# A change to a kernel

A Trainium2 kernel in Tile. Each change is traced through the code before it is run; then its result is given, and at the end why.

## The inputs

From the reference program:

~~~python
D_MODEL = 1024
BATCH = 1
SEQ = 256
DEPTH = 2
D_MIX = D_MODEL
D_LRU = 3 * D_MODEL // 8
D_RET = 3 * D_MODEL // 8
D_SSM = D_MIX - D_LRU - D_RET
LRU_HEADS = 6
LRU_BLOCK = D_LRU // LRU_HEADS
CONV_WIDTH = 4
LRU_C = 8.0
RET_HEADS = 6
RET_HEAD_DIM = D_RET // RET_HEADS
RET_CHUNK = 128
ROPE_BASE = 10000.0
SSM_GROUP = 16
SSM_GROUPS = D_SSM // SSM_GROUP
SSM_STATE = 64
D_FF = ((8 * D_MODEL // 3 + 255) // 256) * 256
N_IN = 2 * D_LRU + 4 * D_RET + D_SSM
SPLITS = (D_LRU, 2 * D_LRU, 2 * D_LRU + D_RET, 2 * D_LRU + 2 * D_RET,
          2 * D_LRU + 3 * D_RET, 2 * D_LRU + 4 * D_RET)
N_MOD = 9
DEEPNORM_ALPHA = (2.0 * DEPTH) ** 0.25
DEEPNORM_BETA = (8.0 * DEPTH) ** -0.25
MACARON_HALF = 0.5
LN_EPS = 1e-5
kernel_name = "hymba_style_lru_retention_s5_macaron_deepnorm"
F32 = jnp.float32
~~~

The reference program's inputs, by name, type and shape:

~~~text
x: float32 [1, 256, 1024]
c: float32 [1, 1024]
positions: int32 [1, 256]
ada_w: float32 [2, 1024, 9216]
ada_b: float32 [2, 9216]
ln_g: float32 [2, 3, 1024]
ln_b: float32 [2, 3, 1024]
ffn1_w1: float32 [2, 1024, 2816]
ffn1_w3: float32 [2, 1024, 2816]
ffn1_w2: float32 [2, 2816, 1024]
mix_w_in: float32 [2, 1024, 2560]
conv_w: float32 [2, 4, 384]
conv_b: float32 [2, 384]
lru_wa: float32 [2, 6, 64, 64]
lru_ba: float32 [2, 384]
lru_wx: float32 [2, 6, 64, 64]
lru_bx: float32 [2, 384]
lru_lam: float32 [2, 384]
ret_gn_g: float32 [2, 384]
ret_gn_b: float32 [2, 384]
ssm_lam_re: float32 [2, 16, 64]
ssm_lam_im: float32 [2, 16, 64]
ssm_log_step: float32 [2, 16]
ssm_b_re: float32 [2, 16, 64, 16]
ssm_b_im: float32 [2, 16, 64, 16]
ssm_c_re: float32 [2, 16, 16, 64]
ssm_c_im: float32 [2, 16, 16, 64]
ssm_d: float32 [2, 256]
ssm_w_glu: float32 [2, 256, 256]
ssm_b_glu: float32 [2, 256]
mix_w_out: float32 [2, 1024, 1024]
ffn2_w1: float32 [2, 1024, 2816]
ffn2_w3: float32 [2, 1024, 2816]
ffn2_w2: float32 [2, 2816, 1024]
~~~

## The kernel

This version passes the check below. Parts that the changes do not touch are left out, as marked.

~~~python
import math
from contextlib import ExitStack
import concourse.bass as bass
import concourse.tile as tile
from concourse import mybir
from concourse._compat import with_exitstack
F32 = mybir.dt.float32
F32R = mybir.dt.float32r
I32 = mybir.dt.int32
AF = mybir.ActivationFunctionType
ALU = mybir.AluOpType
PSUM = bass.MemoryType.PSUM
L, D, T, FF = 2, 1024, 256, 2816
KD = D // 128
H, DH, CH = 6, 64, 128
ALPHA = (2.0 * L) ** 0.25
EPS = 1e-5
MAGIC = 1.5 * 2.0 ** 23
TWO_PI = 2.0 * math.pi
PI_IN = 3.1415925
C_ID, C_MASK, C_QD, C_KD, C_INV, C_END = 0, 128, 896, 1280, 1286, 1318
R_LNG, R_LNB, R_CW, R_CB, R_BA, R_BX, R_LAM = 0, 24, 48, 60, 63, 66, 69
R_SD, R_BG, R_LR, R_LI, R_LS, R_C = 72, 74, 76, 84, 96, 104
def _cw_parts():
    import numpy as np
    parts, rest = [], TWO_PI
    for _ in range(3):
        m, e = math.frexp(rest)
        p = math.floor(m * 2 ** 11) / 2 ** 11 * 2.0 ** e
        parts.append(p)
        rest -= p
    parts.append(float(np.float32(rest)))
    return parts
CW = _cw_parts()
# ... lines 35 to 50 left out
FFN_SLOTS = 21
HB = 4
RB = 3
@with_exitstack
def trunk_kernel(ctx: ExitStack, tc: tile.TileContext, a: dict, cst: bass.AP, out: bass.AP):
    nc = tc.nc
    V, S, G, PE, SP = nc.vector, nc.scalar, nc.gpsimd, nc.tensor, nc.sync
    cp = ctx.enter_context(tc.tile_pool(name="cp", bufs=1))
    wp = ctx.enter_context(tc.tile_pool(name="wp", bufs=HB))
    s4 = ctx.enter_context(tc.tile_pool(name="s4", bufs=13))
    s2 = ctx.enter_context(tc.tile_pool(name="s2", bufs=12))
    sm = ctx.enter_context(tc.tile_pool(name="sm", bufs=8))
    pr = ctx.enter_context(tc.tile_pool(name="pr", bufs=4, space=PSUM))
    py = ctx.enter_context(tc.tile_pool(name="py", bufs=2, space=PSUM))
    dp = ctx.enter_context(tc.tile_pool(name="dp", bufs=1, space=bass.MemoryType.DRAM))
    def t4(shape, name, dt=F32):
        return s4.tile(shape, dt, tag="s4", name=name)
    def t2(shape, name, dt=F32):
        return s2.tile(shape, dt, tag="s2", name=name)
    def small(shape, name):
        return sm.tile(shape, F32, tag="sm", name=name)
    def tiny(shape, name):
        return sm.tile(shape, F32, tag="ti", name=name, bufs=10)
    def bank(name):
        return pr.tile([128, 512], F32, tag="r", name=name)
    def acc2(name):
        return py.tile([128, 1024], F32, tag="y", name=name)
    cs = cp.tile([128, C_END], F32, name="cs")
    ident = cs[:, C_ID:C_ID + 128]
    cond = cp.tile([128, KD], F32, name="cond")
    hpi = cp.tile([128, 1], F32, name="hpi")
    mhalf = cp.tile([128, 6], F32, name="mhalf")
    PT = cp.tile([128, L, 128], F32, name="PT")
    abT = cp.tile([128, L, 72], F32, name="abT")
    x_res = cp.tile([128, 2, D], F32, name="x_res")
    xTh = cp.tile([128, 2, KD, 128], F32R, name="xTh")
    xTl = cp.tile([128, 2, KD, 128], F32R, name="xTl")
    modFM = cp.tile([128, L, 12, KD], F32, name="modFM")
    SB = cp.tile([128, L, 3, 2, KD], F32, name="SB")
    rc = cp.tile([128, 2, 32], F32, name="rc")
    rs = cp.tile([128, 2, 2, 32], F32, name="rs")
    sp8 = cp.tile([128, 2, L, 3], F32, name="sp8")
    ssmq = cp.tile([128, L, 8, 3], F32, name="ssmq")
    cs8 = cp.tile([128, 2, L, 8, 8], F32, name="cs8")
    gates = cp.tile([128, 2, 3, 128], F32, name="gates")
    glu = cp.tile([128, 2, 256], F32, name="glu")
    gn = cp.tile([128, 2, 384], F32, name="gn")
    BT = cp.tile([128, 2, 2, 128], F32, name="BT")
    CT = cp.tile([128, 3, 8, 2, 16], F32, name="CT")
    gtd = {}
    def fm(l, row, n):
        return PT[:, l, row:row + n]
    def reduce_2pi(x, shape, nm, stages=2):
        k, kp = small(shape, nm + "k"), small(shape, nm + "p")
        for st in range(stages):
            u = 4096.0 if (stages == 2 and st == 0) else 1.0
            G.tensor_scalar(k, x, 1.0 / (TWO_PI * u), MAGIC, op0=ALU.mult, op1=ALU.add)
            G.tensor_scalar(k, k, MAGIC, None, op0=ALU.subtract)
            for p in CW:
                G.tensor_scalar(kp, k, -p * u, None, op0=ALU.mult)
                G.tensor_tensor(x, x, kp, op=ALU.add)
        G.tensor_scalar(x, x, PI_IN, -PI_IN, op0=ALU.min, op1=ALU.max)
    def cosine(dst, tmp, x):
        S.activation(tmp, x, AF.Abs)
        S.activation(dst, tmp, AF.Sin, bias=hpi, scale=-1.0)
    class Piece:
        def __init__(self, shape, src, nm, lo_eng):
            self.raw = wp.tile([128, 2048], F32, tag="raw", name=nm, bufs=RB)
            self.shape, self.nm, self.lo_eng = shape, nm, lo_eng
            n = shape[0] * shape[1]
            SP.dma_start(self.raw[:, :n].rearrange("p (k f) -> p k f", k=shape[0]), src)
        def convert(self):
            n = self.shape[0] * self.shape[1]
            hi = wp.tile([128, 2048], F32R, tag="wh", name=self.nm + "h")
            lo = wp.tile([128, 2048], F32R, tag="wl", name=self.nm + "l")
            S.copy(hi[:, :n], self.raw[:, :n])
            self.lo_eng.tensor_tensor(lo[:, :n], self.raw[:, :n], hi[:, :n].bitcast(F32), op=ALU.subtract)
            self.hi = hi[:, :n].rearrange("p (k f) -> p k f", k=self.shape[0])
            self.lo = lo[:, :n].rearrange("p (k f) -> p k f", k=self.shape[0])
    descs = []
    def add_desc(shape, src, nm, eng=None):
        descs.append((shape, src, nm, eng or V))
    def rows_k(w, r0, r1, c0, c1):
        return w[r0:r1, c0:c1].rearrange("(k p) f -> p k f", p=128)
    def ffn_descs(l, s):
        w1, w3, w2 = [a[f"ffn{1 if s == 0 else 2}_{n}"][l] for n in ("w1", "w3", "w2")]
        for c in range(5):
            for w, nm in ((w1, "w1"), (w3, "w3")):
                if l == s == 0 and (c == 0 or (c == 1 and nm == "w1")):
                    continue
                for h in range(2):
# ... lines 142 to 147 left out
        for w, nm in ((w1, "w1"), (w3, "w3")):
# ... lines 149 to 152 left out
    OUT_ORDER = [(0, 1), (6, 7), (2, 3), (4, 5)]
    def mixer_descs(l):
        win, wout = a["mix_w_in"][l], a["mix_w_out"][l]
        def cols(c0, nm, eng=None):
            add_desc([8, 256], rows_k(win, 0, D, c0, c0 + 256), f"{nm}{l}", eng)
# ... lines 158 to 170 left out
    st = {"next": 0, "live": 0}
    ready = []
    def load_next():
        ready.append(Piece(*descs[st["next"]]))
        st["next"] += 1
        st["live"] += 1
        return ready[-1]
    def pump():
        while st["live"] < HB and st["next"] < len(descs):
            load_next().convert()
    def take():
        if not ready:
            pump()
        return ready.pop(0)
    def release(n=1):
        st["live"] -= n
    evq, postq, finq, bgq, adaq, lateq = [], [], [], [], [], []
    rate = [0.0, 0.0]
    def run(q):
        items, q[:] = list(q), []
        for f in items:
            f()
    def set_bg(items, slots, wait=0):
        bgq.extend(items)
        rate[0] = len(bgq) / slots
        rate[1] = -wait * rate[0]
    def slot():
        run(evq)
        pump()
        rate[1] += rate[0]
        run(lateq)
        run(adaq)
        while rate[1] >= 1.0 and bgq:
            bgq.pop(0)()
            rate[1] -= 1.0
    def flush_bg():
        while bgq:
            bgq.pop(0)()
            run(adaq)
        run(adaq)
        run(lateq)
    def mm3(o, lh, ll, rh, rl, start, stop):
        PE.matmul(o, lh, rh, start=start, stop=False)
        PE.matmul(o, lh, rl, start=False, stop=False)
        PE.matmul(o, ll, rh, start=False, stop=stop)
    def add_cond(acc, raw, kk, first, on_v):
        ck = cond[:, kk:kk + 1]
        if first:
            S.activation(acc, raw, AF.Identity, scale=ck)
        elif on_v:
            V.scalar_tensor_tensor(out=acc, in0=raw, scalar=ck, in1=acc, op0=ALU.mult, op1=ALU.add)
        else:
            S.activation(raw, raw, AF.Identity, scale=ck)
            G.tensor_tensor(acc, acc, raw, op=ALU.add)
    def ada_vec(l, j, ring=False):
        box = {}
        def item(q):
            if ring:
                rr = wp.tile([128, 2048], F32, tag="raw", name=f"adar{l}_{j}_{q}", bufs=RB)
# ... lines 230 to 254 left out
        def join():
            G.tensor_tensor(box["a"], box["a"], box["g"], op=ALU.add)
            finq.append(fin)
        def fin():
            aa = box["a"]
            for h in range(2):
                ps = bank(f"adas{l}_{j}{h}")
                for k in range(4):
                    kk = 4 * h + k
                    PE.transpose(ps[:, k * 128:(k + 1) * 128], aa[:, kk * 128:(kk + 1) * 128], ident)
                V.tensor_reduce(modFM[:, l, j, 4 * h:4 * h + 4], ps.rearrange("p (k t) -> p k t", k=4),
                                axis=mybir.AxisListType.X, op=ALU.add)
            V.tensor_tensor(modFM[:, l, j, :], modFM[:, l, j, :], abT[:, l, 8 * j:8 * j + 8], op=ALU.add)
            if j % 3 == 2:
                finq.append(gate_row)
        def gate_row():
            pt = bank(f"gtt{l}_{j}")
            PE.transpose(pt[0:32, 0:128], modFM[:, l, j:j + 4, :].rearrange("p j k -> p (j k)"), ident)
            row = small([32, 128], f"gtr{l}_{j}")
            S.mul(row, pt[0:32, 0:128], 1.0 if j == 5 else 0.5)
            gtd[l, j // 3] = dp.tile([D], F32, name=f"gtd{l}_{j}")
            SP.dma_start(gtd[l, j // 3].rearrange("(k p) -> k p", p=128), row[0:8, :])
        return [lambda q=q: item(q) for q in range(4)]
    def ln_of(l, s):
        return (l, s - 1) if s else ((l - 1, 2) if l else None)
    def make_SB(l, s):
        sh, sc = modFM[:, l, 3 * s, :], modFM[:, l, 3 * s + 1, :]
        So, Bo = SB[:, l, s, 0, :], SB[:, l, s, 1, :]
        V.tensor_scalar(So, sc, 1.0, None, op0=ALU.add)
        prev = ln_of(l, s)
        if prev is None:
            V.tensor_copy(Bo, sh)
        else:
            pl, ps = prev
            V.tensor_tensor(Bo, So, fm(pl, R_LNB + 8 * ps, 8), op=ALU.mult)
            V.tensor_tensor(Bo, Bo, sh, op=ALU.add)
            V.tensor_tensor(So, So, fm(pl, R_LNG + 8 * ps, 8), op=ALU.mult)
# ... lines 292 to 307 left out
    def split_half(t, h, m):
        V.tensor_tensor(xTl[:, t, 4 * h:4 * h + 4, :], m, xTh[:, t, 4 * h:4 * h + 4, :].bitcast(F32), op=ALU.subtract)
    def to_features(l, s, t):
        pss = []
        for h in range(2):
            ps = bank(f"xt{l}{s}{t}{h}")
            for k in range(4):
                kk = 4 * h + k
                PE.transpose(ps[:, k * 128:(k + 1) * 128], x_res[:, t, kk * 128:(kk + 1) * 128], ident)
            pss.append(ps)
        ms = [scale_half(l, s, t, h, pss[h], (V, S)[h]) for h in range(2)]
        for h in range(2):
            split_half(t, h, ms[h])
    def bcast_row(src, nm):
        b = t4([128, D], nm)
        SP.dma_start(b, src.rearrange("(o f) -> o f", o=1).to_broadcast([128, D]))
        return b
    class End:
        def __init__(self, l, s, nxt):
            self.l, self.s, self.nxt = l, s, nxt
            self.gt = bcast_row(gtd[l, s], f"gt{l}{s}")
            self.g = bcast_row(a["ln_g"][l, s], f"lng{l}{s}")
            self.b = bcast_row(a["ln_b"][l, s], f"lnb{l}{s}")
        def norm(self, t, y):
            l, s = self.l, self.s
            xr = x_res[:, t, :]
            tm = t4([128, D], f"tm{l}{s}{t}")
            st_ = tiny([128, 2, 6], f"st{l}{s}{t}")
            V.tensor_tensor(tm, y, self.gt, op=ALU.mult)
            V.scalar_tensor_tensor(out=xr, in0=xr, scalar=ALPHA, in1=tm, op0=ALU.mult, op1=ALU.add)
            for h in range(2):
                V.bn_stats(st_[:, h, :], xr[:, h * 512:(h + 1) * 512])
            mv = tiny([128, 2], f"mv{l}{s}{t}")
            V.bn_aggr(mv, st_)
            rstd = tiny([128, 1], f"rstd{l}{s}{t}")
            V.tensor_scalar(mv[:, 1:2], mv[:, 1:2], EPS, None, op0=ALU.add)
            G.tensor_tensor(rstd, mv[:, 1:2], mhalf[:, 0:1], op=ALU.pow)
            nm = tiny([128, 1], f"nm{l}{s}{t}")
            V.scalar_tensor_tensor(out=nm, in0=mv[:, 0:1], scalar=-1.0, in1=rstd, op0=ALU.mult, op1=ALU.mult)
            V.tensor_scalar(xr[:, 0:512], xr[:, 0:512], mv[:, 0:1], rstd, op0=ALU.subtract, op1=ALU.mult)
            S.activation(xr[:, 512:1024], xr[:, 512:1024], AF.Identity, bias=nm, scale=rstd)
            if self.nxt is None:
                for h in range(2):
                    hs = slice(h * 512, (h + 1) * 512)
                    V.tensor_tensor(xr[:, hs], xr[:, hs], self.g[:, hs], op=ALU.mult)
                    V.tensor_tensor(xr[:, hs], xr[:, hs], self.b[:, hs], op=ALU.add)
                    SP.dma_start(out[0, t * 128:(t + 1) * 128, hs], xr[:, hs])
        def features(self, t):
            if self.nxt is None:
                return
            to_features(*self.nxt, t)
            xr = x_res[:, t, :]
            G.tensor_tensor(xr, xr, self.g, op=ALU.mult)
            G.tensor_tensor(xr, xr, self.b, op=ALU.add)
    def ffn(l, s, nxt, xT1, late, begin=None):
        widths = [512] * 5 + [256]
        y = []
        h1, h3, hb, sl, gT = {}, {}, {}, {}, {}
        def up(ps, t, p, ks, n):
            for k in ks:
                kk = k % p.hi.shape[1]
                mm3(ps[:, :n], xTh[:, t, k, :], xTl[:, t, k, :], p.hi[:, kk, :], p.lo[:, kk, :], k == 0, k == KD - 1)
        def silu(c, t):
            n = widths[c]
            sl[t] = t2([128, 512], f"sl{l}{s}{c}{t}")
            S.activation(sl[t][:, :n], h1[t][:, :n], AF.Silu)
        def gate(c, t):
            n = widths[c]
            g = sl[t]
            V.tensor_tensor(g[:, :n], h3[t][:, :n], g[:, :n], op=ALU.mult)
            postq.append(lambda: trans(c, t, g))
        def trans(c, t, g):
            n = widths[c]
            ps = bank(f"gp{l}{s}{c}{t}")
            for k in range(n // 128):
                PE.transpose(ps[:, k * 128:(k + 1) * 128], g[:, k * 128:(k + 1) * 128], ident)
            def evac():
                gh = t2([128, 512], f"gh{l}{s}{c}{t}", F32R)
                gl = t2([128, 512], f"gl{l}{s}{c}{t}", F32R)
                S.copy(gh[:, :n], ps[:, :n])
                V.tensor_tensor(gl[:, :n], ps[:, :n], gh[:, :n].bitcast(F32), op=ALU.subtract)
                gT[c, t] = (gh, gl)
            evq.append(evac)
        def down(c, t, p, i):
            gh, gl = gT[c, t]
            for kk in range(2):
                k = 2 * i + kk
                ks = slice(k * 128, (k + 1) * 128)
                for h in range(2):
                    hs = slice(h * 512, (h + 1) * 512)
                    mm3(y[t][:, hs], gh[:, ks], gl[:, ks], p.hi[:, kk, hs], p.lo[:, kk, hs],
                        c == 0 and k == 0, c == 5 and k == 1)
# ... lines 400 to 469 left out
        for t in range(2):
            if t:
                slot()
            h1[t] = bank(f"h1{l}{s}5{t}")
            up(h1[t], t, p[0], range(8), 256)
            h3[t] = bank(f"h3{l}{s}5{t}")
            up(h3[t], t, p[1], range(8), 256)
            run(postq)
            evq.append(lambda t=t: (silu(5, t), gate(5, t)))
            if t:
                release(2)
        slot()
        q = [take() for _ in range(2)]
        down(4, 0, q[0], 0)
        run(postq)
        run(evq)
        down(4, 0, q[1], 1)
# ... lines 487 to 499 left out
        release()
        end.norm(1, y[1])
        return lambda: end.features(1)
    def rotary_tables():
        posi = sm.tile([128, 2, 1], I32, tag="posi", name="posi", bufs=1)
        SP.dma_start(posi, a["positions"].rearrange("b (t p o) -> p (b t) o", p=128, o=1))
        posf = tiny([128, 2], "posf")
        ang, ca = small([128, 2, 32], "ang"), small([128, 2, 32], "ca")
        def angles():
            V.tensor_copy(posf, posi[:, :, 0])
            for t in range(2):
                V.tensor_scalar(ang[:, t, :], cs[:, C_INV:C_END], posf[:, t:t + 1], None, op0=ALU.mult)
            reduce_2pi(ang, [128, 2, 32], "ang")
            lateq.append(sines)
        def sines():
            cosine(rc, ca, ang)
            S.activation(rs[:, :, 1, :], ang, AF.Sin)
            S.mul(rs[:, :, 0, :], rs[:, :, 1, :], -1.0)
        lateq.append(angles)
    def lru_params():
        lam = PT[:, :, R_LAM:R_LAM + 3]
        nl, e, z, z2, p = [tiny([128, L, 3], f"lp{i}") for i in range(5)]
        G.tensor_scalar(nl, lam, -1.0, None, op0=ALU.mult)
        def exps():
            S.activation(e, lam, AF.Abs)
            S.activation(e, e, AF.Exp, scale=-1.0)
            lateq.append(series)
        def series():
            V.tensor_scalar(z, e, 2.0, None, op0=ALU.add)
            V.reciprocal(z, z)
            G.tensor_tensor(z, z, e, op=ALU.mult)
            G.tensor_tensor(z2, z, z, op=ALU.mult)
            G.tensor_scalar(p, z2, 1.0 / 17.0, None, op0=ALU.mult)
            for n in (15, 13, 11, 9, 7, 5, 3):
                G.tensor_scalar(p, p, 1.0 / n, None, op0=ALU.add)
                G.tensor_tensor(p, p, z2, op=ALU.mult)
            G.tensor_scalar(p, p, 1.0, 2.0, op0=ALU.add, op1=ALU.mult)
            G.tensor_tensor(p, p, z, op=ALU.mult)
            G.tensor_scalar(nl, nl, 0.0, None, op0=ALU.max)
            G.tensor_tensor(nl, nl, p, op=ALU.add)
            G.tensor_scalar(sp8[:, 0], nl, 8.0, None, op0=ALU.mult)
            G.tensor_scalar(sp8[:, 1], nl, -8.0, None, op0=ALU.mult)
        lateq.append(exps)
    def ssm_steps():
        lr, li = PT[:, :, R_LR:R_LR + 8], PT[:, :, R_LI:R_LI + 8]
        sh = [128, L, 8]
        mag, er, ei = ssmq[:, :, :, 0], ssmq[:, :, :, 1], ssmq[:, :, :, 2]
        box = {}
        def angles():
            dt, x, thv = tiny(sh, "sdt"), tiny(sh, "sx"), small(sh, "sth")
            S.activation(dt, PT[:, :, R_LS:R_LS + 8], AF.Exp)
            G.tensor_tensor(x, lr, dt, op=ALU.mult)
            G.tensor_tensor(thv, li, dt, op=ALU.mult)
            reduce_2pi(thv, sh, "sth")
            an, cav = small([128, L, 8, 8], "san"), small([128, L * 64], "sca")
            for n in range(8):
                G.tensor_scalar(an[:, :, :, n], thv, float(2 ** n), None, op0=ALU.mult)
            av = an.rearrange("p l j n -> p (l j n)")
            reduce_2pi(av, [128, L * 64], "san", stages=1)
            def sines():
                cosine(cs8[:, 0].rearrange("p l j n -> p (l j n)"), cav, av)
                S.activation(cs8[:, 1].rearrange("p l j n -> p (l j n)"), av, AF.Sin)
                S.activation(mag, x, AF.Exp)
                lateq.append(steps)
            lateq.append(lambda: lateq.append(sines))
        def steps():
            zr, zi, den, d2 = [tiny(sh, f"sz{i}") for i in range(4)]
            V.tensor_tensor(den, lr, lr, op=ALU.mult)
            V.tensor_tensor(d2, li, li, op=ALU.mult)
            V.tensor_tensor(den, den, d2, op=ALU.add)
            V.reciprocal(den, den)
            G.tensor_tensor(zr, mag, cs8[:, 0, :, :, 0], op=ALU.mult)
            G.tensor_tensor(zi, mag, cs8[:, 1, :, :, 0], op=ALU.mult)
            G.tensor_scalar(zr, zr, 1.0, None, op0=ALU.subtract)
            G.tensor_tensor(er, zr, lr, op=ALU.mult)
            G.tensor_tensor(d2, zi, li, op=ALU.mult)
            G.tensor_tensor(er, er, d2, op=ALU.add)
            G.tensor_tensor(er, er, den, op=ALU.mult)
            G.tensor_tensor(ei, zi, lr, op=ALU.mult)
            G.tensor_tensor(d2, zr, li, op=ALU.mult)
            G.tensor_tensor(ei, ei, d2, op=ALU.subtract)
            G.tensor_tensor(ei, ei, den, op=ALU.mult)
        angles()
    class MixParams:
        pass
    def mix_params(l, P):
        box = {}
        def load():
            for w, nm in enumerate(("lru_wa", "lru_wx")):
                for par in range(2):
                    SP.dma_start(gates[par * 64:par * 64 + 64, w, :, par * 64:par * 64 + 64],
                                 a[nm][l].rearrange("(j g) i o -> i j g o", g=2)[:, :, par, :])
            SP.dma_start(glu, a["ssm_w_glu"][l].rearrange("(k p) f -> p k f", p=128))
            for i, nm in enumerate(("ret_gn_g", "ret_gn_b")):
                SP.dma_start(gn[:, i, :], a[nm][l].rearrange("(o f) -> o f", o=1).to_broadcast([128, 384]))
            ld = t4([128, 3, 256], f"ldp{l}")
            wk = t4([128, 4, 256], f"wkp{l}")
            box["b"] = ld[:, 0, :].rearrange("p (i j h) -> p i j h", i=2, h=16)
            for i, nm in enumerate(("ssm_b_re", "ssm_b_im")):
                SP.dma_start(box["b"][:, i], a[nm][l].rearrange("(j g) s h -> (g s) j h", g=2))
            box["c"] = []
            for i, nm in enumerate(("ssm_c_re", "ssm_c_im")):
                cn = ld[:, 1 + i, :].rearrange("p (u d s) -> p u d s", u=2, d=2)
                src = a[nm][l].rearrange("(u g) h s -> (g h) u s", u=2)
                for d in range(2):
                    SP.dma_start(cn[:, :, d, :], src)
                box["c"].append(cn)
            box["E"] = [wk[:, i, :].rearrange("p (j g h) -> p j g h", g=2, h=16) for i in range(2)]
            box["p"] = [wk[:, 2 + i, :].rearrange("p (i j h) -> p i j h", i=2, h=16) for i in range(2)]
            for i in range(2):
                G.memset(box["E"][i], 0.0)
        def b_coef():
            bb = box["b"]
# ... lines 613 to 642 left out
        def table_start():
            P.tcs = [t4([128, 8, 128], f"tc{l}"), t4([128, 8, 128], f"ts{l}")]
            G.memset(P.tcs[0][:, :, 0:1], 1.0)
            G.memset(P.tcs[1][:, :, 0:1], 0.0)
# ... lines 647 to 660 left out
        def table_decay():
            mg = t4([128, 8, 128], f"mg{l}")
            G.tensor_copy(mg, ssmq[:, l, :, 0:1].to_broadcast([128, 8, 128]))
            G.memset(mg[:, :, 0:1], 0.0)
            P.mg = mg
            P.mag = ssmq[:, l, :, 0:1]
            P.e128 = (cs8[:, 0, l, :, 7:8], cs8[:, 1, l, :, 7:8])
        def t_a():
            table_start()
            for n in range(5):
                table_step(n)
        return [load, b_coef, t_a, lambda: table_step(5), lambda: table_step(6), table_decay]
    def mixer(l, P, nxt, xT1, bg1, bg2):
        qk = [t4([128, 12, 64], f"qk{l}{t}") for t in range(2)]
        zq = [None, None]
        def mm_t(o, t, p):
            for k in range(KD):
                mm3(o, xTh[:, t, k, :], xTl[:, t, k, :], p.hi[:, k, :], p.lo[:, k, :], k == 0, k == KD - 1)
        def mm_f(o, p, cc):
            w = slice(cc * 128, (cc + 1) * 128)
            for k in range(KD):
                mm3(o, p.hi[:, k, w], p.lo[:, k, w], xTh[:, :, k, :], xTl[:, :, k, :], k == 0, k == KD - 1)
        def rot(t, c):
            zc = zq[t][:, c * 384:c * 384 + 384].rearrange("p (h r i) -> p h r i", r=2, i=32)
            cb = rc[:, t, :].rearrange("p (a b i) -> p a b i", a=1, b=1).to_broadcast([128, 6, 2, 32])
            A = t2([128, 6, 2, 32], f"ra{l}{t}{c}")
            B = t2([128, 6, 2, 32], f"rb{l}{t}{c}")
            V.tensor_tensor(A, zc, cb, op=ALU.mult)
            for r in range(2):
                sb = rs[:, t, r, :].rearrange("p (a i) -> p a i", a=1).to_broadcast([128, 6, 32])
                V.tensor_tensor(B[:, :, r, :], zc[:, :, 1 - r, :], sb, op=ALU.mult)
            G.tensor_tensor(qk[t][:, 6 * c:6 * c + 6, :].rearrange("p h (r i) -> p h r i", r=2), A, B, op=ALU.add)
# ... lines 693 to 719 left out
        def lru_in(i):
            bl[i] = bank(f"bl{l}{i}")
            p = take()
            for cc in range(2):
                mm_f(bl[i][:, cc * 256:(cc + 1) * 256], p, cc)
            release()
        def conv(j):
            S.activation(uc[:, j, :], up[:, j, 0:256], AF.Identity, bias=fm(l, R_CB + j, 1), scale=fm(l, R_CW + j, 1))
            for k in range(1, 4):
                V.scalar_tensor_tensor(out=uc[:, j, :], in0=up[:, j, k:k + 256], scalar=fm(l, R_CW + 3 * k + j, 1),
                                       in1=uc[:, j, :], op0=ALU.mult, op1=ALU.add)
        bb = [None] * 8
        def bu_mm(*js):
            for j in js:
                bb[j] = bank(f"bu{l}{j}")
                rr = slice(32 * (j % 4), 32 * (j % 4) + 32)
                for i in range(2):
                    PE.matmul(bb[j][:, i * 256:i * 256 + 256], BT[rr, i, j // 4, :], us[rr, j // 4, :])
# ... lines 738 to 780 left out
        def zq1(i):
            mm_t(zq[1][:, i * 256:(i + 1) * 256], 1, p[i])
            release()
# ... lines 784 to 816 left out
        def ret_T(t):
            for w_, dst, nm in ((0, qT, "qT"), (1, kT, "kT")):
                tp = bank(f"qkt{l}{t}{w_}")
                for i in range(3):
                    PE.transpose(tp[:, i * 128:(i + 1) * 128],
                                 qk[t][:, 6 * w_ + 2 * i:6 * w_ + 2 * i + 2, :].rearrange("p h d -> p (h d)"), ident)
                dst[t] = t2([128, 384], f"{nm}{l}{t}")
                S.copy(dst[t], tp[:, 0:384])
                if t == 1 and w_ == 0:
                    V.tensor_tensor(qTd, tp[:, 0:384], cs[:, C_QD:C_KD], op=ALU.mult)
        def ret_scores(t):
            sc = acc2(f"sc{l}{t}")
            for h in range(H):
                ph = slice((h % 2) * 64, (h % 2) * 64 + 64)
                hc = slice((h // 2) * 128, (h // 2) * 128 + 128)
                sc0 = (h % 2) * 512 + (h // 2) * 128
                PE.matmul(sc[:, sc0:sc0 + 128], kT[t][ph, hc], qT[t][ph, hc])
            pm[t] = t4([128, 2, 384], f"pm{l}{t}")
            for rr in range(2):
                V.tensor_tensor(pm[t][:, rr, :], sc[:, rr * 512:rr * 512 + 384],
                                cs[:, C_MASK + rr * 384:C_MASK + rr * 384 + 384], op=ALU.mult)
# ... lines 838 to 858 left out
        av = t4([128, 3, 256], f"av{l}")
# ... lines 860 to 862 left out
        V.tensor_tensor(iu, iu, uc, op=ALU.mult)
        S.activation(uc, av, AF.Square)
        V.scalar_tensor_tensor(out=r, in0=uc, scalar=1.0, in1=r, op0=ALU.add, op1=ALU.mult)
# ... lines 866 to 884 left out
        V.tensor_tensor(iu, iu, r, op=ALU.mult)
# ... lines 886 to 888 left out
        V.tensor_tensor(hs, hs, gl, op=ALU.mult)
        def put(k0, nk, src, ts=range(2)):
            for t in ts:
                hi = xTh[:, t, k0:k0 + nk, :]
                sv = src[:, :, t * 128:(t + 1) * 128]
                S.copy(hi, sv)
                V.tensor_tensor(xTl[:, t, k0:k0 + nk, :], sv, hi.bitcast(F32), op=ALU.subtract)
# ... lines 896 to 905 left out
        def ret_out(t):
            o = bank(f"o{l}{t}")
            if t == 1:
                for i in range(3):
                    PE.matmul(o[:, i * 128:(i + 1) * 128], qTd[:, i * 128:(i + 1) * 128],
                              kv[:, i].rearrange("p r e -> p (r e)"), start=(i == 0), stop=False)
            for h in range(H):
                hd = slice(h * 64, (h + 1) * 64)
                PE.matmul(o[:, hd], pm[t][:, h % 2, (h // 2) * 128:(h // 2) * 128 + 128], vv[t][:, hd],
                          start=(t == 0), stop=(t == 0 or h == H - 1))
            ov[t] = o[:, 0:384].rearrange("p (h d) -> p h d", d=64)
# ... lines 917 to 929 left out
        def gn_b(t):
            dv, var = dvs[t], vars_[t]
            V.tensor_tensor(dv, dv, var.to_broadcast([128, 6, 64]), op=ALU.mult)
            dvf = dv.rearrange("p h d -> p (h d)")
            G.tensor_tensor(dvf, dvf, gn[:, 0, :], op=ALU.mult)
            G.tensor_tensor(dvf, dvf, gn[:, 1, :], op=ALU.add)
        def ret_put(t):
            dvf = dvs[t].rearrange("p h d -> p (h d)")
            tp = bank(f"yrt{l}{t}")
            for i in range(3):
                PE.transpose(tp[:, i * 128:(i + 1) * 128], dvf[:, i * 128:(i + 1) * 128], ident)
            hi = xTh[:, t, 3:6, :]
            tv = tp[:, 0:384].rearrange("p (k t) -> p k t", k=3)
            S.copy(hi, tv)
            V.tensor_tensor(xTl[:, t, 3:6, :], tv, hi.bitcast(F32), op=ALU.subtract)
# ... lines 945 to 971 left out
        V.tensor_tensor(sg, sg, ys, op=ALU.mult)
# ... lines 973 to 980 left out
        def outp(t, p, n, first, last):
            for i, k in enumerate(OUT_ORDER[n]):
                for h in range(2):
                    hs_ = slice(h * 512, (h + 1) * 512)
                    mm3(y[t][:, hs_], xTh[:, t, k, :], xTl[:, t, k, :], p.hi[:, i, hs_], p.lo[:, i, hs_],
                        first and i == 0, last and i == 1)
# ... lines 987 to 1006 left out
        end.norm(1, y[1])
        return lambda: end.features(1)
    row_tiles = {}
    def param_loads():
        r = row_tiles["r"] = t4([128, L, 128], "rows")
        ls = row_tiles["ls"] = tiny([128, L, 2, 1], "lsrow")
        G.memset(r, 0.0)
        todo = []
        for row, nm, n in ((R_LNG, "ln_g", 24), (R_LNB, "ln_b", 24), (R_CW, "conv_w", 12)):
            todo.append((r[row:row + n, :, :], a[nm].rearrange("l s (k p) -> (s k) l p", p=128)))
        for row, nm, n in ((R_CB, "conv_b", 3), (R_BA, "lru_ba", 3), (R_BX, "lru_bx", 3), (R_LAM, "lru_lam", 3),
                           (R_SD, "ssm_d", 2), (R_BG, "ssm_b_glu", 2)):
            todo.append((r[row:row + n, :, :], a[nm].rearrange("l (k p) -> k l p", p=128)))
        for row, nm in ((R_LR, "ssm_lam_re"), (R_LI, "ssm_lam_im")):
            todo.append((r[row:row + 8, :, :], a[nm].rearrange("l (j g) s -> j l (g s)", g=2)))
        todo.append((ls[R_LS:R_LS + 8], a["ssm_log_step"].rearrange("l (j g o) -> j l g o", g=2, o=1)))
        return [lambda o=o, i=i: SP.dma_start(o, i) for o, i in todo]
    def param_transposes():
        r, ls = row_tiles["r"], row_tiles["ls"]
        V.tensor_copy(r[R_LS:R_LS + 8].rearrange("j l (g s) -> j l g s", g=2),
                      ls[R_LS:R_LS + 8].to_broadcast([8, L, 2, 64]))
        pt = bank("pt")
        for l in range(L):
            PE.transpose(pt[:, l * 128:(l + 1) * 128], r[:, l, :], ident)
        S.copy(PT.rearrange("p l r -> p (l r)"), pt[:, 0:L * 128])
    def ada_bias_load():
        r = row_tiles["a"] = t4([128, L, 128], "arows")
        G.memset(r, 0.0)
        SP.dma_start(r[0:72, :, :], a["ada_b"].rearrange("l (k p) -> k l p", p=128))
    def ada_bias_transpose():
        pt = bank("pta")
        for l in range(L):
            PE.transpose(pt[:, l * 128:(l + 1) * 128], row_tiles["a"][:, l, :], ident)
        S.copy(abT, pt[:, 0:L * 128].rearrange("p (l r) -> p l r", l=L)[:, :, 0:72])
    SECTIONS = [(0, 2), (2, 2), (4, 2), (6, 2)]
    G_SHARE = [4, 5, 5, 5]
    class StartPiece:
        def __init__(self, nm, nk, srcs):
            self.nm, self.nk = nm, nk
            self.raw = wp.tile([128, 2048], F32, tag="raw", name=nm, bufs=RB)
            self.hi = wp.tile([128, 2048], F32R, tag="wh", name=nm + "h")
            self.lo = wp.tile([128, 2048], F32R, tag="wl", name=nm + "l")
            for i, src in enumerate(srcs):
                SP.dma_start(self.part(self.raw, i), src)
        def part(self, x, i):
            n = self.nk * 512
            return x[:, i * n:(i + 1) * n].rearrange("p (k f) -> p k f", k=self.nk)
        def convert(self, i, eng):
            raw, hi, lo = [self.part(x, i) for x in (self.raw, self.hi, self.lo)]
            S.copy(hi, raw)
            eng.tensor_tensor(lo, raw, hi.bitcast(F32), op=ALU.subtract)
    def begin(hs):
        w1, w3 = a["ffn1_w1"][0], a["ffn1_w3"][0]
        cfm = tiny([128, KD, 1], "cfm")
        SP.dma_start(cfm, a["c"].rearrange("b (k p o) -> p (b k) o", p=128, o=1))
        SP.dma_start(ident, cst[:, C_ID:C_ID + 128])
        ada_bias_load()
        G.memset(mhalf, -0.5)
        G.memset(hpi, math.pi / 2)
        cth = tiny([128, KD], "cth")
        S.activation(cth, cfm[:, :, 0], AF.Tanh, scale=0.5)
        V.scalar_tensor_tensor(out=cond, in0=cth, scalar=1.0, in1=cfm[:, :, 0], op0=ALU.add, op1=ALU.mult)
        V.tensor_scalar(cond, cond, 0.5, None, op0=ALU.mult)
        xs = [t4([128, D], f"xs{t}") for t in range(2)]
        secs, params = [], param_loads()
        def load_section(n):
            k0, nk = SECTIONS[n]
            f0, f1 = k0 * 128, (k0 + nk) * 128
            raws = []
            for j in range(2):
                for q in range(2):
                    raw = t4([128, 4, f1 - f0], f"adaf{n}{j}{q}")
                    SP.dma_start(raw, rows_k(a["ada_w"][0], q * 512, q * 512 + 512, j * D + f0, j * D + f1))
                    raws += [raw[:, k, :] for k in range(4)]
                    if n and params:
                        params.pop(0)()
            if n == 0:
                for t in range(2):
                    SP.dma_start(x_res[:, t, :], a["x"][0, t * 128:(t + 1) * 128, :])
            p0 = StartPiece(f"ws{n}0", nk, [rows_k(w, f0, f1, 0, 512) for w in (w1, w3)])
            p1 = StartPiece(f"ws{n}1", nk, [rows_k(w1, f0, f1, 512, 1024)])
# ... lines 1088 to 1090 left out
        def ada_g(n):
            raws, _, _, _, acg = secs[n]
            for kk in range(G_SHARE[n]):
                add_cond(acg, raws[kk], kk, kk == 0, False)
# ... lines 1095 to 1097 left out
        for n, (k0, nk) in enumerate(SECTIONS):
            nf = nk * 128
            raws, p0, p1, acc, acg = secs[n]
            if n + 1 < len(SECTIONS):
                load_section(n + 1)
            todo = [[(0, kk) for kk in range(G_SHARE[n], 8)], [(1, kk) for kk in range(8)]]
            while todo[0] or todo[1]:
                for c in todo[:1] if n == 0 and todo[0] else todo:
                    if c:
                        j, kk = c.pop(0)
                        if kk == (0 if j else G_SHARE[n]):
                            V.tensor_scalar(acc[:, j, :], raws[8 * j + kk], cond[:, kk:kk + 1], None, op0=ALU.mult)
# ... lines 1110 to 1114 left out
            def x_trans(t):
                xt.append(acc2(f"xt{t}"))
                for k in range(KD):
                    PE.transpose(xt[t][:, k * 128:(k + 1) * 128], x_res[:, t, k * 128:(k + 1) * 128], ident)
            if n == 0:
                x_trans(0)
                S.copy(xs[0], xt[0])
                ps = bank("adas0")
            else:
                ps = acc2(f"adas{n}")
            for j in range(2):
                for k in range(nk):
                    src = acg if j == 0 and G_SHARE[n] == 8 else acc[:, j, :]
                    PE.transpose(ps[:, (j * nk + k) * 128:(j * nk + k + 1) * 128], src[:, k * 128:(k + 1) * 128], ident)
            if n == 0:
                x_trans(1)
            else:
                products(2, 1)
            p0.convert(0, G)
            if 0 < n < len(SECTIONS) - 1:
                ada_g(n + 1)
            if n == 0:
                S.copy(xs[1], xt[1])
                ha = acc2("h1001")
                hs[2].update({t: ha[:, t * 512:(t + 1) * 512] for t in range(2)})
                hs[0].update({t: bank(f"h1000{t}") for t in range(2)})
                hs[1].update({t: bank(f"h3000{t}") for t in range(2)})
            mo = modFM[:, 0, 0:2, k0:k0 + nk]
            V.tensor_reduce(mo, ps[:, 0:2 * nf].rearrange("p (j k t) -> p j k t", j=2, k=nk),
                            axis=mybir.AxisListType.X, op=ALU.add)
            V.tensor_tensor(mo, mo, abT[:, 0, 0:16].rearrange("p (j k) -> p j k", j=2)[:, :, k0:k0 + nk], op=ALU.add)
            V.tensor_scalar(SB[:, 0, 0, 0, k0:k0 + nk], modFM[:, 0, 1, k0:k0 + nk], 1.0, None, op0=ALU.add)
            ms = []
            for t in range(2):
                m = t2([128, nk, 128], f"m{n}{t}")
                for k in range(nk):
# ... lines 1151 to 1154 left out
                    else:
                        S.activation(m[:, k, :], sk, AF.Identity, bias=Bk, scale=Sk)
                (S.copy if t else V.tensor_copy)(xTh[:, t, k0:k0 + nk, :], m)
                ms.append(m)
            for t in range(2):
                sec = (slice(None), t, slice(k0, k0 + nk))
                V.tensor_tensor(xTl[sec], ms[t], xTh[sec].bitcast(F32), op=ALU.subtract)
            p0.convert(1, V)
            p1.convert(0, G)
            if n == 0:
                ada_g(1)
            if n == len(SECTIONS) - 1:
                for _ in range(2):
                    load_next()
            def products(i0, ni, n=n, k0=k0, nk=nk, p0=p0, p1=p1):
                for t in range(2):
                    for i in range(i0, i0 + ni):
                        p, pi = ((p0, 0), (p0, 1), (p1, 0))[i]
                        hi, lo = p.part(p.hi, pi), p.part(p.lo, pi)
                        for k in range(nk):
                            kk = k0 + k
                            mm3(hs[i][t], xTh[:, t, kk, :], xTl[:, t, kk, :], hi[:, k, :], lo[:, k, :],
                                kk == 0, kk == KD - 1)
# ... lines 1178 to 1182 left out
        products(2, 1)
        for p in list(ready):
            p.convert()
        postq.append(param_transposes)
        SP.dma_start(cs[:, C_MASK:C_END], cst[:, C_MASK:C_END])
    with tc.manual_schedule():
        Ps = [MixParams() for _ in range(L)]
        def ada(*mods, ring=False):
            return [f for l, j in mods for f in ada_vec(l, j, ring=ring)]
        def attach(items, extra):
            return [(lambda f=f, g=extra.get(i): (f(), g and g())) for i, f in enumerate(items)]
        def ffn_late(*todo):
            def f():
                run(finq)
                for x in todo:
                    make_SB(*x)
            return f
        nxt_feat = None
        for l in range(L):
            mp = mix_params(l, Ps[l])
            if l == 0:
                av = ada((0, 2), (0, 3), (0, 4), (0, 6))
                extra = {3: rotary_tables, 4: lru_params,
                         5: ssm_steps, 6: mp[0], 9: mp[1], 10: mp[2], 11: mp[3], 13: mp[4], 14: mp[5]}
                bg = attach(av, extra)
            else:
                bg = attach(ada((1, 3), (1, 4), (1, 6), (1, 7)), {2: mp[0], 4: mp[1], 6: mp[2], 8: mp[3], 10: mp[4], 12: mp[5]})
            set_bg(bg, *((FFN_SLOTS - 2, 2) if l == 0 else (FFN_SLOTS,)))
            nxt_feat = ffn(l, 0, (l, 1), nxt_feat, ffn_late((l, 1)), None if l else begin)
            nxt_feat = mixer(l, Ps[l], (l, 2), nxt_feat, ada((l, 5), ring=True),
                             ada((0, 7), ring=True) if l == 0 else [])
            if l == 0:
                bg = ada((0, 8), (1, 0), (1, 1), (1, 2))
                todo = [(1, 0)]
            else:
                bg, todo = ada((1, 8)), []
            set_bg(bg, FFN_SLOTS if l == 0 else 10)
            nxt_feat = ffn(l, 2, (l + 1, 0) if l + 1 < L else None, nxt_feat, ffn_late(*todo))
_INS = ['x', 'c', 'positions', 'ada_w', 'ada_b', 'ln_g', 'ln_b', 'ffn1_w1', 'ffn1_w3', 'ffn1_w2',
        'mix_w_in', 'conv_w', 'conv_b', 'lru_wa', 'lru_ba', 'lru_wx', 'lru_bx', 'lru_lam',
# ... lines 1223 to 1225 left out
def kernel(**inputs):
# ... lines 1227 to 1231 left out
    for name in _INS:
        v = np.ascontiguousarray(inputs[name])
        arrays[f"in_{name}_dram"] = v
        aps[name] = nc.dram_tensor(f"in_{name}_dram", v.shape, mybir.dt.from_np(v.dtype), kind="ExternalInput").ap()
    c = _consts()
    arrays["in_cst_dram"] = c
    cst = nc.dram_tensor("in_cst_dram", c.shape, F32, kind="ExternalInput").ap()
    out = nc.dram_tensor("out_0_dram", (1, T, D), F32, kind="ExternalOutput").ap()
# ... lines 1240 to 1244 left out
~~~

## The check

Each version is built for the chip and then run in the instruction-level simulator with its race detector on. The run must end, and the outputs must be finite and agree with the reference within bounds. A version can fail by a data race, a semaphore race, a deadlock, NaN or inf, wrong values, a read of memory that it has not written, or a refusal by the build. The simulator fills memory that was never written with NaN and refuses most reads of bytes that still belong to an earlier tile. Tile gives a tile its slot at its first write; tiles of one tag take their slots in the order in which the code first writes them, while other ready work may be reordered; a deadlock over slots is found when the kernel is built.

## Change 1, to the kernel above

~~~diff
--- before.py
+++ after.py
@@ -100,16 +100,13 @@
     gtd = {}
     def fm(l, row, n):
         return PT[:, l, row:row + n]
-    def reduce_2pi(x, shape, nm, stages=2):
-        k, kp = small(shape, nm + "k"), small(shape, nm + "p")
-        for st in range(stages):
-            u = 4096.0 if (stages == 2 and st == 0) else 1.0
-            G.tensor_scalar(k, x, 1.0 / (TWO_PI * u), MAGIC, op0=ALU.mult, op1=ALU.add)
-            G.tensor_scalar(k, k, MAGIC, None, op0=ALU.subtract)
-            for p in CW:
-                G.tensor_scalar(kp, k, -p * u, None, op0=ALU.mult)
-                G.tensor_tensor(x, x, kp, op=ALU.add)
-        G.tensor_scalar(x, x, PI_IN, -PI_IN, op0=ALU.min, op1=ALU.max)
+    def reduce_turns(x, k, u):
+        V.tensor_scalar(k, x, 1.0 / (TWO_PI * u), MAGIC, op0=ALU.mult, op1=ALU.add)
+        V.tensor_scalar(k, k, MAGIC, None, op0=ALU.subtract)
+        for p in CW:
+            V.scalar_tensor_tensor(out=x, in0=k, scalar=-p * u, in1=x, op0=ALU.mult, op1=ALU.add)
+    def clamp_pi(x):
+        V.tensor_scalar(x, x, PI_IN, -PI_IN, op0=ALU.min, op1=ALU.max)
     def cosine(dst, tmp, x):
         S.activation(tmp, x, AF.Abs)
         S.activation(dst, tmp, AF.Sin, bias=hpi, scale=-1.0)
@@ -500,86 +497,82 @@
         release()
         end.norm(1, y[1])
         return lambda: end.features(1)
-    def rotary_tables():
-        posi = sm.tile([128, 2, 1], I32, tag="posi", name="posi", bufs=1)
-        SP.dma_start(posi, a["positions"].rearrange("b (t p o) -> p (b t) o", p=128, o=1))
-        posf = tiny([128, 2], "posf")
-        ang, ca = small([128, 2, 32], "ang"), small([128, 2, 32], "ca")
-        def angles():
-            V.tensor_copy(posf, posi[:, :, 0])
-            for t in range(2):
-                V.tensor_scalar(ang[:, t, :], cs[:, C_INV:C_END], posf[:, t:t + 1], None, op0=ALU.mult)
-            reduce_2pi(ang, [128, 2, 32], "ang")
-            lateq.append(sines)
-        def sines():
-            cosine(rc, ca, ang)
-            S.activation(rs[:, :, 1, :], ang, AF.Sin)
-            S.mul(rs[:, :, 0, :], rs[:, :, 1, :], -1.0)
-        lateq.append(angles)
-    def lru_params():
-        lam = PT[:, :, R_LAM:R_LAM + 3]
-        nl, e, z, z2, p = [tiny([128, L, 3], f"lp{i}") for i in range(5)]
-        G.tensor_scalar(nl, lam, -1.0, None, op0=ALU.mult)
-        def exps():
-            S.activation(e, lam, AF.Abs)
-            S.activation(e, e, AF.Exp, scale=-1.0)
-            lateq.append(series)
-        def series():
-            V.tensor_scalar(z, e, 2.0, None, op0=ALU.add)
-            V.reciprocal(z, z)
-            G.tensor_tensor(z, z, e, op=ALU.mult)
-            G.tensor_tensor(z2, z, z, op=ALU.mult)
-            G.tensor_scalar(p, z2, 1.0 / 17.0, None, op0=ALU.mult)
-            for n in (15, 13, 11, 9, 7, 5, 3):
-                G.tensor_scalar(p, p, 1.0 / n, None, op0=ALU.add)
-                G.tensor_tensor(p, p, z2, op=ALU.mult)
-            G.tensor_scalar(p, p, 1.0, 2.0, op0=ALU.add, op1=ALU.mult)
-            G.tensor_tensor(p, p, z, op=ALU.mult)
-            G.tensor_scalar(nl, nl, 0.0, None, op0=ALU.max)
-            G.tensor_tensor(nl, nl, p, op=ALU.add)
-            G.tensor_scalar(sp8[:, 0], nl, 8.0, None, op0=ALU.mult)
-            G.tensor_scalar(sp8[:, 1], nl, -8.0, None, op0=ALU.mult)
-        lateq.append(exps)
-    def ssm_steps():
+    pb = {}
+    def param_exps():
+        e, dt, x = [small([128, L, n], f"pe{i}") for i, n in enumerate((3, 8, 8))]
+        mag = ssmq[:, :, :, 0]
+        S.activation(e, PT[:, :, R_LAM:R_LAM + 3], AF.Abs)
+        S.activation(e, e, AF.Exp, scale=-1.0)
+        S.activation(dt, PT[:, :, R_LS:R_LS + 8], AF.Exp)
+        G.tensor_tensor(x, PT[:, :, R_LR:R_LR + 8], dt, op=ALU.mult)
+        S.activation(mag, x, AF.Exp)
+        pb.update(e=e, dt=dt)
+    def param_steps():
         lr, li = PT[:, :, R_LR:R_LR + 8], PT[:, :, R_LI:R_LI + 8]
         sh = [128, L, 8]
-        mag, er, ei = ssmq[:, :, :, 0], ssmq[:, :, :, 1], ssmq[:, :, :, 2]
-        box = {}
         def angles():
-            dt, x, thv = tiny(sh, "sdt"), tiny(sh, "sx"), small(sh, "sth")
-            S.activation(dt, PT[:, :, R_LS:R_LS + 8], AF.Exp)
-            G.tensor_tensor(x, lr, dt, op=ALU.mult)
-            G.tensor_tensor(thv, li, dt, op=ALU.mult)
-            reduce_2pi(thv, sh, "sth")
-            an, cav = small([128, L, 8, 8], "san"), small([128, L * 64], "sca")
+            ang, k = small([128, 64 + 8 * L], "ang"), small([128, 128], "angk")
+            pb.update(ang=ang, k=k)
+            posf = tiny([128, 2], "posf")
+            V.tensor_copy(posf, pb["posi"][:, :, 0])
+            for t in range(2):
+                V.tensor_scalar(ang[:, 32 * t:32 * t + 32], cs[:, C_INV:C_END], posf[:, t:t + 1], None, op0=ALU.mult)
+            V.tensor_tensor(ang[:, 64:].rearrange("p (l j) -> p l j", l=L), li, pb["dt"], op=ALU.mult)
+            reduce_turns(ang, k[:, 0:64 + 8 * L], 4096.0)
+        def angles2():
+            ang = pb["ang"]
+            reduce_turns(ang, pb["k"][:, 0:64 + 8 * L], 1.0)
+            clamp_pi(ang)
+        def powers():
+            th = pb["ang"][:, 64:].rearrange("p (l j) -> p l j", l=L)
+            an = pb["an"] = small([128, 8 * L * 8], "san")
+            av = an.rearrange("p (l j n) -> p l j n", l=L, n=8)
             for n in range(8):
-                G.tensor_scalar(an[:, :, :, n], thv, float(2 ** n), None, op0=ALU.mult)
-            av = an.rearrange("p l j n -> p (l j n)")
-            reduce_2pi(av, [128, L * 64], "san", stages=1)
-            def sines():
-                cosine(cs8[:, 0].rearrange("p l j n -> p (l j n)"), cav, av)
-                S.activation(cs8[:, 1].rearrange("p l j n -> p (l j n)"), av, AF.Sin)
-                S.activation(mag, x, AF.Exp)
-                lateq.append(steps)
-            lateq.append(lambda: lateq.append(sines))
-        def steps():
+                V.tensor_scalar(av[:, :, :, n], th, float(2 ** n), None, op0=ALU.mult)
+            reduce_turns(an, pb["k"], 1.0)
+            clamp_pi(an)
+        def sines():
+            ang, ca, an, cav = pb["ang"], small([128, 64], "ca"), pb["an"], small([128, 128], "sca")
+            rf = ang[:, 0:64].rearrange("p (t i) -> p t i", t=2)
+            cosine(cs8[:, 0].rearrange("p l j n -> p (l j n)"), cav, an)
+            S.activation(cs8[:, 1].rearrange("p l j n -> p (l j n)"), an, AF.Sin)
+            cosine(rc, ca.rearrange("p (t i) -> p t i", t=2), rf)
+            S.activation(rs[:, :, 1, :], rf, AF.Sin)
+            S.mul(rs[:, :, 0, :], rs[:, :, 1, :], -1.0)
+        def factors():
+            mag, er, ei = ssmq[:, :, :, 0], ssmq[:, :, :, 1], ssmq[:, :, :, 2]
             zr, zi, den, d2 = [tiny(sh, f"sz{i}") for i in range(4)]
             V.tensor_tensor(den, lr, lr, op=ALU.mult)
             V.tensor_tensor(d2, li, li, op=ALU.mult)
             V.tensor_tensor(den, den, d2, op=ALU.add)
             V.reciprocal(den, den)
-            G.tensor_tensor(zr, mag, cs8[:, 0, :, :, 0], op=ALU.mult)
-            G.tensor_tensor(zi, mag, cs8[:, 1, :, :, 0], op=ALU.mult)
-            G.tensor_scalar(zr, zr, 1.0, None, op0=ALU.subtract)
-            G.tensor_tensor(er, zr, lr, op=ALU.mult)
-            G.tensor_tensor(d2, zi, li, op=ALU.mult)
-            G.tensor_tensor(er, er, d2, op=ALU.add)
-            G.tensor_tensor(er, er, den, op=ALU.mult)
-            G.tensor_tensor(ei, zi, lr, op=ALU.mult)
-            G.tensor_tensor(d2, zr, li, op=ALU.mult)
-            G.tensor_tensor(ei, ei, d2, op=ALU.subtract)
-            G.tensor_tensor(ei, ei, den, op=ALU.mult)
-        angles()
+            V.tensor_tensor(zr, mag, cs8[:, 0, :, :, 0], op=ALU.mult)
+            V.tensor_tensor(zi, mag, cs8[:, 1, :, :, 0], op=ALU.mult)
+            V.tensor_scalar(zr, zr, 1.0, None, op0=ALU.subtract)
+            V.tensor_tensor(er, zr, lr, op=ALU.mult)
+            V.tensor_tensor(ei, zi, lr, op=ALU.mult)
+            V.tensor_tensor(d2, zi, li, op=ALU.mult)
+            V.tensor_tensor(zr, zr, li, op=ALU.mult)
+            V.tensor_tensor(er, er, d2, op=ALU.add)
+            V.tensor_tensor(ei, ei, zr, op=ALU.subtract)
+            V.tensor_tensor(er, er, den, op=ALU.mult)
+            V.tensor_tensor(ei, ei, den, op=ALU.mult)
+        def softplus():
+            lam, e = PT[:, :, R_LAM:R_LAM + 3], pb["e"]
+            nl, z, z2, p = [tiny([128, L, 3], f"lp{i}") for i in range(4)]
+            V.tensor_scalar(nl, lam, -1.0, 0.0, op0=ALU.mult, op1=ALU.max)
+            V.tensor_scalar(z, e, 2.0, None, op0=ALU.add)
+            V.reciprocal(z, z)
+            V.tensor_tensor(z, z, e, op=ALU.mult)
+            V.tensor_tensor(z2, z, z, op=ALU.mult)
+            V.tensor_scalar(p, z2, 1.0 / 17.0, None, op0=ALU.mult)
+            for n in (15, 13, 11, 9, 7, 5, 3):
+                V.scalar_tensor_tensor(out=p, in0=p, scalar=1.0 / n, in1=z2, op0=ALU.add, op1=ALU.mult)
+            V.scalar_tensor_tensor(out=p, in0=p, scalar=1.0, in1=z, op0=ALU.add, op1=ALU.mult)
+            V.scalar_tensor_tensor(out=nl, in0=p, scalar=2.0, in1=nl, op0=ALU.mult, op1=ALU.add)
+            V.tensor_scalar(sp8[:, 0], nl, 8.0, None, op0=ALU.mult)
+            V.tensor_scalar(sp8[:, 1], nl, -8.0, None, op0=ALU.mult)
+        return [angles, angles2, powers, sines, factors, softplus]
     class MixParams:
         pass
     def mix_params(l, P):
@@ -1019,6 +1012,8 @@
             todo.append((r[row:row + n, :, :], a[nm].rearrange("l (k p) -> k l p", p=128)))
         for row, nm in ((R_LR, "ssm_lam_re"), (R_LI, "ssm_lam_im")):
             todo.append((r[row:row + 8, :, :], a[nm].rearrange("l (j g) s -> j l (g s)", g=2)))
+        pb["posi"] = sm.tile([128, 2, 1], I32, tag="posi", name="posi", bufs=1)
+        todo.append((pb["posi"], a["positions"].rearrange("b (t p o) -> p (b t) o", p=128, o=1)))
         todo.append((ls[R_LS:R_LS + 8], a["ssm_log_step"].rearrange("l (j g o) -> j l g o", g=2, o=1)))
         return [lambda o=o, i=i: SP.dma_start(o, i) for o, i in todo]
     def param_transposes():
@@ -1078,8 +1073,9 @@
                     raw = t4([128, 4, f1 - f0], f"adaf{n}{j}{q}")
                     SP.dma_start(raw, rows_k(a["ada_w"][0], q * 512, q * 512 + 512, j * D + f0, j * D + f1))
                     raws += [raw[:, k, :] for k in range(4)]
-                    if n and params:
-                        params.pop(0)()
+                    for f in params[:2 if n else 0]:
+                        f()
+                        params.pop(0)
             if n == 0:
                 for t in range(2):
                     SP.dma_start(x_res[:, t, :], a["x"][0, t * 128:(t + 1) * 128, :])
@@ -1130,6 +1126,9 @@
                 x_trans(1)
             else:
                 products(2, 1)
+            if n == len(SECTIONS) - 1:
+                param_transposes()
+                param_exps()
             p0.convert(0, G)
             if 0 < n < len(SECTIONS) - 1:
                 ada_g(n + 1)
@@ -1183,7 +1182,6 @@
         products(2, 1)
         for p in list(ready):
             p.convert()
-        postq.append(param_transposes)
         SP.dma_start(cs[:, C_MASK:C_END], cst[:, C_MASK:C_END])
     with tc.manual_schedule():
         Ps = [MixParams() for _ in range(L)]
@@ -1202,8 +1200,8 @@
             mp = mix_params(l, Ps[l])
             if l == 0:
                 av = ada((0, 2), (0, 3), (0, 4), (0, 6))
-                extra = {3: rotary_tables, 4: lru_params,
-                         5: ssm_steps, 6: mp[0], 9: mp[1], 10: mp[2], 11: mp[3], 13: mp[4], 14: mp[5]}
+                extra = dict(enumerate(param_steps()))
+                extra.update({6: mp[0], 9: mp[1], 10: mp[2], 11: mp[3], 13: mp[4], 14: mp[5]})
                 bg = attach(av, extra)
             else:
                 bg = attach(ada((1, 3), (1, 4), (1, 6), (1, 7)), {2: mp[0], 4: mp[1], 6: mp[2], 8: mp[3], 10: mp[4], 12: mp[5]})
~~~

### Trace

1. The diff, hunk by hunk.
   - `reduce_2pi` (GpSimd) becomes `reduce_turns` and `clamp_pi` (Vector), with the scratch `k` passed in.
   - `rotary_tables`, `lru_params` and `ssm_steps` become `param_exps` and six `param_steps` closures; tags `sm` (8 slots) and `ti` (10 slots), outputs `rc`, `rs`, `cs8`, `ssmq`, `sp8`.
   - `param_loads` gains the `posi` DMA, so its list is one longer.
   - `load_section` issues up to two parameter DMAs per trip instead of one.
   - In `begin`, at `n == 3`, `param_transposes()` and `param_exps()` are called before `p0.convert(0, G)`. This touches PSUM tag `r`.
   - `postq.append(param_transposes)` is removed.
   - `extra` holds the six steps at 0..5, then `mp[...]` as before.

2. Parameter loads. The list holds 3 + 6 + 2 + 1 (`posi`) + 1 (`ls`) = 13. `load_section(1)` has four trips of two, so 8 go; `load_section(2)` takes 2, 2, 1, 0. The slice `params[:2 if n else 0]` is a copy, and each call is followed by one `pop(0)`, so each closure runs once. `load_section(2)` is called at n = 1, so all 13 DMAs precede the transposes at n = 3. Every row that the transpose reads has its `G.memset(r, 0.0)` or its DMA before it.

3. Arithmetic of the range reduction. The old pair computed `k * (-p*u)` and then added it to `x`; `scalar_tensor_tensor(out=x, in0=k, scalar=-p*u, in1=x, mult, add)` is the same sum. The width is 64 + 8*2 = 80 for `ang` and 128 for `san`; `k` has 128 columns and is sliced `0:80` for the first. The rotary angles and SSM angles get both the 4096 stage and the 1 stage as before, then the clamp. The powers get the single stage. Equal results.

4. Factors. `d2 = zi*li`, and only after `er = zr*lr` does `zr = zr*li` overwrite `zr`. Then `er + d2` and `ei - zr` give zr·lr + zi·li and zi·lr − zr·li, as in the old text. In `softplus` the loop is `(p + 1/n) * z2`, then `(p+1)*z`, then `2p + max(-lam, 0)`. The old form was `2(p+1)*z` plus the same maximum. Closed by algebra.

5. First reads of the new names. `pb["posi"]` is set in `param_loads`, called in `begin`; `e` and `dt` are set in `param_exps`. `angles` reads `cs[:, C_INV:C_END]`, whose DMA is the last line of `begin`, while the background items run from `slot()`, after it. `ang` and `k` come from step 0, `an` from step 2. `mag` is written in `param_exps` and read in `factors`. The new operands of Vector and GpSimd are in SBUF.

6. Slots of `sm`: `e`, `dt`, `x`, `ang`, `angk`, `san`, `ca`, `sca` are eight tiles for eight slots, and `x` is dead after `S.activation(mag, x, AF.Exp)`. None of the eight waits on a ninth. In `ti`, `posf` and four tiles each from `factors` and `softplus` are short-lived against ten slots. No cycle there.

7. PSUM slots at the moved call. `pr` is `bufs=4`, one bank each, tag `r`. `param_transposes` does `pt = bank("pt")`, so it needs one of these four. Which are held at n = 3? At n = 0 the code sets
   `hs[0].update({t: bank(f"h1000{t}") for t in range(2)})` and
   `hs[1].update({t: bank(f"h3000{t}") for t in range(2)})`.
   That is four tiles of tag `r`. `hs[2]` sits in `acc2("h1001")`, tag `y`.

8. Have the four been written by then? Tile gives a slot at first write. The call of `products` for i = 0 and 1 lies in lines 1178 to 1182, left out. The printed slots bound it: tag `wh` has `bufs=HB` = 4, and each section takes two (`p0`, `p1`). Sections 0 and 1 fill all four, so section 2's `p0.hi` can be written only after a section 0 piece has had its last read. On TensorE `p0` is read only through `((p0, 0), (p0, 1), (p1, 0))[i]` for i = 0 and 1, which are `hs[0]` and `hs[1]`. The `kk == 0` products into those four banks therefore precede section 2's or section 3's conversions in a build that completes. By n = 3 all four slots of `r` are taken.

9. Can one of the four be free at n = 3? Each accumulates with `kk == 0` as start and `kk == KD - 1` as stop. `KD - 1` = 7 belongs to section `(6, 2)`, which is n = 3. Those products read `xTh[:, t, 6:8, :]`, written further down in the same pass, after `mo`, `SB` and `m`. The `silu` and `gate` reads of `h1` and `h3` come in `ffn`, after `begin`. None of the four can be released before the section 3 products on TensorE and the reads behind them.

10. The new order on TensorE at n = 3 is: transposes of `acc` into `adas3` (tag `y`), `products(2, 1)` of section 2 (`hs[2]`), then `PE.transpose(pt[:, ...], r[:, l, :], ident)`, then section 3's products. The first write of `pt` waits for a release of tag `r`. That release waits for section 3's products, which stand behind the `pt` transpose in the same program order. The Trainium skill's TensorE page says matmuls start and complete in program order, with only weight loads pulled ahead, so the engine cannot pass the blocked transpose.

11. Might the build reorder the ready products ahead of `pt`? The body is inside `with tc.manual_schedule():`, and the code hand-places work through `evq`, `postq` and `lateq`, which points to order as written. Under free reordering the products could run first and the cycle would open, since no section 3 product reads `PT`. That leaves a residual chance. ScalarE is caught too: `S.copy(PT..., pt...)` and the `param_exps` activations stand before `S.activation(m[:, k, :], sk, ...)` and the `S.copy` of `p0.convert`, both needed by section 3's products.

12. Does the old placement confirm the count? There `postq.append(param_transposes)` stood after the final `products(2, 1)`, where all writes of the four were issued and their reads could follow. Also `ps = bank("adas0")` is used only at n = 0, before the four are written, and `ps = acc2(...)` afterwards. The four-slot count agrees with both.

13. Weighing. The arithmetic, the loads and the SBUF slots close. The fault met first is `bank("pt")` at n = 3: a fifth live tile on a four-slot tag, whose slot depends on work behind it on the same engine. The forecast is a slot deadlock found at build, with some doubt from possible reordering.

Verdict before the run: it deadlocks (chance of passing: 14 in 100).

### Result

The version deadlocked.

~~~text
DeadlockException: Deadlock detected!
Tile w30011_544 (needed by I-545, InstDMACopy from kernel.py::118) is waiting for a slot of tag 'raw' of pool 'wp' (bufs=3); all of that tag's slots are held by w30010_542, ws30_389, ws31_394.
Tile pt_511 (needed by I-512, InstMatmult from kernel.py::1025) is waiting for a slot of tag 'r' of pool 'pr' (bufs=4); all of that tag's slots are held by h10000_219, h10001_220, h30000_221, h30001_222.
If the tiles on a line above must be live at the same time, raise bufs= for their tag or give some of them another tag.
  line 1238, in kernel: with tile.TileContext(nc) as tc:
~~~

## Trying a fix

Steps 7 to 10 found it: `pt_511` needs a fifth slot of tag `r` (bufs=4) while `h10000_219`, `h10001_220`, `h30000_221` and `h30001_222` hold all four. The `raw` line, with `w30011_544`, likely follows from ScalarE's blocked conversions. The transposes need PSUM outside tag `r`.

~~~diff
--- before.py
+++ after.py
@@ -1017,9 +1017,8 @@
         todo.append((ls[R_LS:R_LS + 8], a["ssm_log_step"].rearrange("l (j g o) -> j l g o", g=2, o=1)))
         return [lambda o=o, i=i: SP.dma_start(o, i) for o, i in todo]
-    def param_transposes():
+    def param_transposes(pt):
         r, ls = row_tiles["r"], row_tiles["ls"]
         V.tensor_copy(r[R_LS:R_LS + 8].rearrange("j l (g s) -> j l g s", g=2),
                       ls[R_LS:R_LS + 8].to_broadcast([8, L, 2, 64]))
-        pt = bank("pt")
         for l in range(L):
             PE.transpose(pt[:, l * 128:(l + 1) * 128], r[:, l, :], ident)
@@ -1128,5 +1127,5 @@
                 products(2, 1)
             if n == len(SECTIONS) - 1:
-                param_transposes()
+                param_transposes(ps[:, 512:768])
                 param_exps()
             p0.convert(0, G)
~~~

At n = 3, `ps` is `acc2("adas3")` with 1024 columns. Its ada transposes fill 2 * 2 * 128 = 512, one bank; the parameter transposes take 256 columns of the second bank. No slot is added, and `S.copy` into `PT` waits on no section 3 product. The remaining risk is a fault in the background steps, such as `sm` slots shared with left-out lines; the eight new tiles and short lives of most make that modest. Chance of passing: 84 in 100.

The patched version passed the check.

The run confirms that the spare columns of `adas3` remove the wait on tag `r`, and that the background steps pass with it; it was not run on a chip. The patch cures the fault, keeps the early transposes and adds no PSUM tile. It gives up a little freedom: the `adas3` slot of tag `y` now stays held until the `S.copy` into `PT` too. The link from the `raw` wait to ScalarE, given as likely, was not tested alone.

## Why change 1 failed

The rule is in the check's text and the message: a tile takes its slot at its first write, and a further tile of a full tag waits for a release. In a hand-ordered schedule, where every release of the tag stands behind that write on the same engine, none comes. Before the change, `postq.append(param_transposes)` after the last `products(2, 1)` protected these lines, since no product of `begin`, and none of the `silu` and `gate` reads of the four banks, then stood behind the transpose.

On a chip. The build stops while the instructions are being ordered, so no program exists and nothing reaches a chip.

The trace in hindsight. Steps 7 to 10 decided it, and the message names the slot holders that step 7 listed. Step 11's doubt, "That leaves a residual chance", is settled: under `tc.manual_schedule()` the build did not run the later products first.
Step 5 is incomplete in "the background items run from `slot()`, after it": `flush_bg` also pops `bgq`; its conclusion on `cs` is not harmed by that.
Step 8's "therefore" does not follow for the point where `pt` is written: the section 0 piece that frees a `wh` slot may be `p1`, which is read for `hs[2]`, so the slot count alone does not show that the four banks were written by then. The message confirms that they were held. The trace did not foresee the second wait, on tag `raw`.
The patched version keeps the loads, arithmetic and `sm` slots of steps 2 to 6, and it passed.

To carry over. When a call that allocates a tile is moved earlier in a hand-ordered schedule, count the tiles of that tag live at the new place. If they fill the tag, check that the last uses of at least one of them neither stand behind the new tile's first write on its engine nor wait for work that does.
